# A change to a kernel

A Trainium2 kernel in Tile. Each change is traced through the code before it is run; then its result is given, and at the end why.

## The inputs

From the reference program:

~~~python
D_MODEL = 1024
BATCH = 1
SEQ = 1024
DEPTH = 2
CHUNK = 64
EPS = 1e-6
GMLP_BLOCK = 128
A_HEADS = 4
A_WIDTH = D_MODEL // 2
A_HEAD_DIM = A_WIDTH // A_HEADS
POOL_WINDOWS = (2, 4, 8, 16)
B_GROUPS = len(POOL_WINDOWS)
B_WIDTH = D_MODEL // 2
B_GROUP_DIM = B_WIDTH // B_GROUPS
AB_IN_WIDTH = 2 * A_WIDTH + B_WIDTH
AB_OUT_WIDTH = A_WIDTH + B_WIDTH
RWKV_HEAD_DIM = 64
RWKV_HEADS = D_MODEL // RWKV_HEAD_DIM
DECAY_RANK = max(32, round(1.8 * D_MODEL ** 0.5 / 32) * 32)
AAA_RANK = max(32, round(1.8 * D_MODEL ** 0.5 / 32) * 32)
MV_RANK = max(32, round(1.3 * D_MODEL ** 0.5 / 32) * 32)
GATE_RANK = max(32, round(0.6 * D_MODEL ** 0.8 / 32) * 32)
GN_EPS = 64e-5
FFN_HIDDEN = ((8 * D_MODEL // 3 + 255) // 256) * 256
N_EVEN = (DEPTH + 1) // 2
N_ODD = DEPTH // 2
kernel_name = "hybrid_gmlp_pool_rwkv7_stream_encoder"
~~~

The reference program's inputs, by name, type and shape:

~~~text
x: float32 [1, 1024, 1024]
mix_norm: float32 [2, 1024]
ffn_norm: float32 [2, 1024]
final_norm: float32 [1024]
ab_w_in: float32 [1, 1024, 1536]
ab_w_out: float32 [1, 1024, 1024]
sgu_gain: float32 [1, 512]
sgu_w_s: float32 [1, 4, 128, 128]
sgu_bias: float32 [1, 4, 128]
pool_w: float32 [1, 4, 128, 128]
pool_scale: float32 [1, 512]
rwkv_mu: float32 [1, 6, 1024]
rwkv_w_r: float32 [1, 1024, 1024]
rwkv_w_k: float32 [1, 1024, 1024]
rwkv_w_v: float32 [1, 1024, 1024]
rwkv_w_o: float32 [1, 1024, 1024]
rwkv_w0: float32 [1, 1024]
rwkv_w1: float32 [1, 1024, 64]
rwkv_w2: float32 [1, 64, 1024]
rwkv_a0: float32 [1, 1024]
rwkv_a1: float32 [1, 1024, 64]
rwkv_a2: float32 [1, 64, 1024]
rwkv_g1: float32 [1, 1024, 160]
rwkv_g2: float32 [1, 160, 1024]
rwkv_k_k: float32 [1, 1024]
rwkv_k_a: float32 [1, 1024]
rwkv_r_k: float32 [1, 16, 64]
rwkv_ln_w: float32 [1, 1024]
rwkv_ln_b: float32 [1, 1024]
rwkv_v0: float32 [0, 1024]
rwkv_v1: float32 [0, 1024, 32]
rwkv_v2: float32 [0, 32, 1024]
ffn_w_gate: float32 [2, 1024, 2816]
ffn_w_up: float32 [2, 1024, 2816]
ffn_w_down: float32 [2, 2816, 1024]
~~~

## The kernel

This version passes the check below. Parts that the changes do not touch are left out, as marked.

~~~python
import math
from contextlib import ExitStack
import concourse.bass as bass
import concourse.tile as tile
from concourse import mybir
from concourse.masks import make_identity
from concourse._compat import with_exitstack
F32 = mybir.dt.float32
F32R = mybir.dt.float32r
AF = mybir.ActivationFunctionType
ALU = mybir.AluOpType
PSUM = bass.MemoryType.PSUM
DRAM = bass.MemoryType.DRAM
P = 128
D = 1024
T = 1024
KT = D // P
HT = 512
# ... lines 19 to 31 left out
LATER = (4, 5, 6, 7, 8, 9, 10)
# ... lines 33 to 41 left out
):
    nc = tc.nc
    act, dve, pool, pe, sp = nc.scalar, nc.vector, nc.gpsimd, nc.tensor, nc.sync
# ... lines 45 to 49 left out
        def tile(self, shape, dt, **kw):
            n = math.prod(shape[1:])
            if n % 64 == 0:
                return self.pl.tile(shape, dt, **kw)
            t = self.pl.tile([shape[0], n + -n % 64], dt, **kw)[:, :n]
            if len(shape) == 3:
                t = t.rearrange("p (a b) -> p a b", b=shape[2])
            elif len(shape) == 4:
                t = t.rearrange("p (a b c) -> p a b c", b=shape[2], c=shape[3])
            return t
    def open_pool(**kw):
        es = ExitStack()
        pl = es.enter_context(tc.tile_pool(reuse_waits="tile", **kw))
        return pl if kw["name"].startswith("wp") else Lines(pl), es
# ... lines 64 to 66 left out
    wst = Lines(ctx.enter_context(tc.tile_pool(name="wst", bufs=3, side="left")))
    dram = ctx.enter_context(tc.tile_pool(name="dram", bufs=1, space=DRAM))
# ... lines 69 to 82 left out
    acts, dests, splits, makes = set(), {}, {}, {}
    def push(key, parts, view=lambda t: t, dest=None):
        plan.append((key, parts, view, dest))
    def load_at(i):
# ... lines 87 to 90 left out
        raw = wst.tile([P, D], F32, tag="raw", name="raw")
# ... lines 92 to 96 left out
    def split_at(i):
# ... lines 98 to 102 left out
        key, _, view, dest = plan[i]
# ... lines 104 to 106 left out
        raw = raws[i]
        to = (dest or whl)()
        if to is None:
            return
        hi, lo = to
        splits.get(key[0], lambda i, *t: split(*t))(key[1], view(raw), view(hi), view(lo))
        ready[i] = hi, lo
    def take(key):
        i = pos[0]
        assert plan[i][0] == key, (plan[i][0], key)
        pos[0] += 1
        split_at(i)
        load_at(i + 1)
        if i + 1 in raws:
            load_at(i + 2)
        split_at(i + 1)
        return ready.pop(i)
    def split(src, hi, lo, eng=None):
        act.activation(hi, src, AF.Copy)
        (eng or dve).tensor_tensor(out=lo, in0=src, in1=hi.bitcast(F32), op=ALU.subtract)
    rows = [slice(0, 64), slice(64, 128)]
    def stack(los):
        def go(n, src, dst, _):
            act.activation(dst, src, AF.Copy)
            r = los[n]
            dve.tensor_tensor(out=dst[r], in0=src[r], in1=dst[r].bitcast(F32), op=ALU.subtract)
# ... lines 133 to 139 left out
    def colblk(w, m, n=P):
        return [(
            lambda raw: raw.rearrange("p (k m) -> p k m", m=P)[:, :, :n],
            w[:, m : m + n].rearrange("(k p) m -> p k m", p=P),
        )]
# ... lines 145 to 165 left out
        for gi, g in enumerate(groups):
# ... lines 167 to 204 left out
    def push_proj(h, nxt=None):
# ... lines 206 to 221 left out
    def push_act(key, src, n=HT):
        acts.add(key)
        for i in range(4):
            yield push((key, i), [(lambda raw: raw.rearrange("p (k t) -> p k t", k=2)[:, :, :n], src[:, 2 * i : 2 * i + 2, :n])],
                 lambda t: t.rearrange("p (k t) -> p k t", k=2)[:, :, :n], dest=lambda i=i: dests[key](i))
# ... lines 227 to 232 left out
    while D0A[-1][-1] < 21:
        f = D0A[-1][-1] + 1
        D0A.append(list(range(f, f + 2 + len(D0A) % 2)))
# ... lines 236 to 238 left out
    hm_d = [dram.tile([P, KT, HT], F32, name=f"hm_d{h}") for h in range(2)]
    hid_d = [dram.tile([P, 22, 2, HT], F32, name=f"hid_d{h}") for h in range(2)]
    wa_d = [dram.tile([P, D], F32, name=f"wa_d{n}") for n in range(2)]
    y_d = [dram.tile([P, KT, HT], F32, name=f"y_d{h}") for h in range(2)]
    h_d = {(h, i): dram.tile([P, KT, HT], F32, name=f"h_d{h}{i}") for h in range(2) for i in range(2)}
    n_d = [dram.tile([P, KT, HT], F32, name=f"n_d{h}") for h in range(2)]
    def push_beside(h, events):
        for i, e in enumerate(events):
# ... lines 247 to 251 left out
    def push_o(h):
        w = rwkv_w_o[0].rearrange("(q a r d) m -> a r d q m", a=2, r=2, d=64)
        return [
            lambda m=m: push(("o", h, m), [
                (lambda raw, a=a, r=r: raw.rearrange("p (q r m) -> p q r m", r=2, m=P)[a * 64 : a * 64 + 64, :, r, :],
# ... lines 257 to 262 left out
    def push_pair(l, i, n, j):
        return colblk((ffn_w_gate, ffn_w_up)[n][l], (2 * i + j) * P)
    FRONT = [(i, 2 * i + j, n, False) for i in PLAIN for j in range(2) for n in range(2)]
    FRONT += [(i, 2 * i, n, True) for i, n in mats(FIRST)]
    for i, f, n, _ in FRONT:
        push(("first", f, n), push_pair(0, i, n, f % 2))
    for i, n in mats(PORDER):
        for j in range(2):
            push((f"full{j}", i, n), push_pair(0, i, n, j))
    def push_d(l, h, groups):
        for g in groups:
            for f in g:
                push(("d", l, h, f), rowblk(ffn_w_down[l], f * P), dest=lambda f=f: dests.get((h, f), lambda: None)())
# ... lines 276 to 281 left out
        e()
    push_d(0, 1, D0B[1])
    o_first = push_o(0)
    o_first[0]()
    push_beside(1, [lambda: None] + o_first[1:] + push_f(1, 0, G1A[0]))
    push_proj(1, ("n1", n_d[1]))
    hid1_d = [dram.tile([P, 22, 2, HT], F32, name=f"hid1_d{h}") for h in range(2)]
    hs_d = [dram.tile([P, KT, HT], F32, name=f"hs_d{h}") for h in range(2)]
    nb_d = dram.tile([P, KT, HT], F32, name="nb_d")
# ... lines 291 to 297 stand in the diff
            next(between, None)
            next(between, None)
    for e in ffn_events(TAIL, True):
        if e == ("d", TAIL[-1]):
            push_units(UNITS[:AHEAD_IN])
        if e[0] != "d":
            push_ffn_event(1, 0, *e)
    push_units(UNITS[AHEAD_IN : AHEAD_IN + 2])
    for go in push_o(1):
        go()
    push_units(UNITS[AHEAD_IN + 2 :])
    for f in range(2 * LATER[0]):
        for kind in "gu":
            push_ffn_event(1, 1, kind, f)
    makes["Full0"] = lambda i: None
# ... lines 313 to 321 stand in the diff
    xlp, xlp_es = open_pool(name="xl0", bufs=1, side="left")
    actp, actp_es = open_pool(name="act0", bufs=1, side="left")
    hb_pool, hb_es = open_pool(name="hb", bufs=1, side="left")
    ha_pool, ha_es = open_pool(name="ha", bufs=1, side="left")
    hB = hb_pool.tile([P, KT, HT], F32, name="hB")
    hA = ha_pool.tile([P, KT, HT], F32, name="hA")
    H = [hA, hB]
    psum = {}
    def open_psum(name, tags):
        es = ExitStack()
        pl = es.enter_context(tc.tile_pool(name=name, bufs=1, space=PSUM, reuse_waits="tile"))
# ... lines 333 to 337 left out
    def mmt():
        return pst("mm")
    def auxt():
        return pst("aux")
    FULL = {"mm": ("mm", 8)}
    DENSE = {"mm": ("mm", 5), "aux": ("aux", 3)}
    MIXED = {"mm": ("mm", 3), "aux": ("sm", 4), "sm": ("sm", 4)}
    PROJ = {"mm": ("mm", 3), "aux": ("aux", 4), "bo": ("bo", 1)}
    ps_es = open_psum("psd0", DENSE)
    def hsl(h):
        return slice(h * HT, (h + 1) * HT)
    newest = [None]
    def mm3(o, whi, wlo, xhi, xlo, first, last):
        pe.matmul(o, whi, xhi, start=first, stop=False)
        pe.matmul(o, whi, xlo, start=False, stop=False)
        newest[0] = pe.matmul(o, wlo, xhi, start=False, stop=last).ins
    def rsqrt(t):
        pool.tensor_tensor(out=t, in0=t, in1=mhalf[:, : t.shape[1]], op=ALU.pow)
    def norm_sums(h):
        acc = nt.tile([P, HT], F32, tag="nacc", bufs=1, name="nacc")
        act.activation(acc, H[h][:, 0, :], AF.Square)
        for k in range(1, KT):
            sq = nt.tile([P, HT], F32, tag="nsq", bufs=2, name="nsq")
            act.activation(sq, H[h][:, k, :], AF.Square)
            dve.tensor_tensor(out=acc, in0=acc, in1=sq, op=ALU.add)
        return acc
    def running_sums(h):
        acc = []
        def add(m):
            if not acc:
                acc.append(nt.tile([P, HT], F32, tag="nacc", bufs=1, name="nacc"))
            sq = nt.tile([P, HT], F32, tag="nsq", bufs=2, name="nsq") if m else acc[0]
            act.activation(sq, H[h][:, m, :], AF.Square)
# ... lines 371 to 380 left out
    def norm_rows(ms, scale=1.0):
        rs = ns.tile([P, 4], F32, tag="nrs", bufs=2, name="nrs")
        dve.tensor_scalar(out=rs, in0=ms, scalar1=scale, scalar2=EPS, op0=ALU.mult, op1=ALU.add)
        rsqrt(rs)
        dg = nt.tile([P, 4, P], F32, tag="nsq", bufs=2, name="ndg")
# ... lines 386 to 394 left out
        return [(pool_[i] if type(pool_) is tuple else pool_).tile([P, KT, n], F32R, tag=t, name=t) for i, t in enumerate(("ahi", "alo"))]
    def norm_split(h, c0, pool_, spill=None, b=None, extra=None):
        if b is None:
            b = norm_scale(h)
        hi, lo = act_tiles(pool_)
# ... lines 400 to 411 left out
        dests[key] = lambda i: [t[:, 2 * i : 2 * i + 2, :].rearrange("p k t -> p (k t)") for t in tiles]
# ... lines 413 to 417 left out
    def dense_steps(o, whi, wlo, xhi, xlo):
        wh, wl = v3(whi), v3(wlo)
# ... lines 420 to 424 left out
        for _ in dense_steps(*args):
            pass
    def residual(m, h, o):
        dve.tensor_tensor(out=H[h][:, m, :], in0=H[h][:, m, :], in1=o, op=ALU.add)
# ... lines 429 to 488 left out
        hn.append(norm_split(h, C_MIX, (xlp, actp)[h], b=norm_rows(xss[:, h * 4 : h * 4 + 4], 1.0 / D)))
# ... lines 490 to 509 left out
            sq = nt.tile([P, HT], F32, tag="nsq", bufs=2, name="vsq")
# ... lines 511 to 555 left out
    for m in ORD_Z:
# ... lines 557 to 559 left out
        prev = None
        for h in range(2):
# ... lines 562 to 575 left out
            prev = zp
# ... lines 577 to 588 left out
            dve.scalar_tensor_tensor(
                out=zq, in0=s[:, 16:], scalar=1.0 / win, in1=zp[:, 16:], op0=ALU.mult, op1=ALU.subtract,
            )
            pooled.append((g, zq))
    for m in range(4):
        whi, wlo = take(("in", m))
        for h in range(2):
            o = mmt()
# ... lines 597 to 603 left out
    for h in range(2):
        hi, lo = act_tiles((xlp, actp)[h])
        ys.append((hi, lo))
        for k in (4, 5, 6, 7, 0, 1, 2, 3):
            src = zt[k - 4, h] if k >= 4 else mx[:, k, hsl(h)]
            act.activation(hi[:, k, :], src, AF.Copy)
            dve.tensor_tensor(out=lo[:, k, :], in0=src, in1=hi[:, k, :].bitcast(F32), op=ALU.subtract)
    KORD = (4, 5, 6, 7, 0, 1, 2, 3)
    def out_steps(w, xs, h, m, kord, after=None):
        wh, wl = v3(w[0]), v3(w[1])
        o = mmt()
        for i, k in enumerate(kord):
            mm3(o, wh[:, k, :], wl[:, k, :], xs[0][:, k, :], xs[1][:, k, :], i == 0, i == KT - 1)
            if i % FINE == FINE - 1 and i < KT - 1:
                yield FINE / KT
        residual(m, h, o)
        if after is not None:
            after(m)
        yield FINE / KT
    for h in range(2):
        acc, add = running_sums(h)
        def after(m):
            sp.dma_start(hm_d[h][:, m, :], H[h][:, m, :])
            add(m)
        for m in range(KT):
            for _ in out_steps(take(("out", h, m)), ys[h], h, m, KORD, after):
                pass
        if h == 0:
            hnA = norm_split(0, C_FFN, xlp, b=norm_bcast(acc[0]))
    l0_es.close()
    ha_es.close()
    def quarter(o, w, x, start):
        wh, wl = v3(w[0]), v3(w[1])
        for k in range(4):
            st = start and k == 0
            pe.matmul(o, wh[:, k, :], x[0][:, k, :], start=st, stop=False, skip_group_check=True)
            pe.matmul(o, wh[:, k, :], x[1][:, k, :], start=False, stop=False, skip_group_check=True)
            pe.matmul(o, wl[:, k, :], x[0][:, k, :], start=False, stop=k == 3, skip_group_check=True)
# ... lines 642 to 648 stand in the diff
    def first_steps(blocks, hn, fp, key="first", to=hid_d, lean=False, between=iter(())):
        b11, b21 = (parts_of(hn, slice(k, k + 4)) for k in (0, 4))
        sg, prev = {}, []
        def small_(tag):
            return fp.tile([P, HT], F32, tag="sg" if lean else tag, bufs=2, name=tag)
        def second(i, f, n, w, o):
            quarter(o, parts_of(w, HI), b21, False)
            if n == 0:
                sg[f] = small_("t2")
                act.activation(sg[f], o, AF.Silu)
            else:
# ... lines 660 to 665 stand in the diff
                        sp.dma_start(to[0][:, f, j], ts[j].bitcast(F32))
                else:
                    save_hidden(fp, 0, f, s, to)
        for i, f, n, kept in blocks:
            w = take((key, f if key == "first" else i, n))
            o = mmt()
            quarter(o, parts_of(w, LO), b11, True)
            if kept:
                t = small_("t1")
                act.activation(t, o, AF.Copy)
                sp.dma_start(p1_d[:, 2 * i + n, :], t)
            next(between, None)
            yield 0.5
            if prev:
                second(*prev.pop())
                yield 0.5
            next(between, None)
            prev.append((i, f, n, w, o))
        second(*prev.pop())
        yield 0.5
    def full_steps(blocks, kept, x, fp, wp, key="full", to=hid_d, pair_of=None):
# ... lines 687 to 693 stand in the diff
            dve.tensor_tensor(out=s2, in0=s1, in1=a11, op=sub)
            b = whl()
            split(s2, *parts_of(b, HI))
            split(s1, *parts_of(b, LO))
            d = parts_of(whl(), LO) if pair_of else [wp.tile([P, HT], F32R, tag=t, bufs=1, name=t) for t in ("s3hi", "s3lo")]
            split(s3, *d)
            dve.tensor_tensor(out=s4, in0=a12, in1=s2, op=sub)
            c = pair_of(i) if pair_of else [wp.tile([P, D], F32R, tag=t, bufs=2, name=t) for t in ("chi", "clo")]
            split(a22, *parts_of(c, LO))
            split(s4, *parts_of(c, HI))
            return b, c, d
        def weights0(i):
            if plan[i][0][1] in kept:
                return None
            w = whl()
# ... lines 709 to 714 stand in the diff
        def finish(i, n, j, s, psum=None):
            if n == 0:
                act.activation(s, s if psum is None else psum, AF.Silu)
                gates[i, j] = s
            else:
                dve.tensor_tensor(out=s, in0=gates.pop((i, j)), in1=s if psum is None else psum, op=ALU.mult)
                save_hidden(fp, j % 2, 2 * i + j // 2, s, to)
        for i, n in blocks:
            k = i in kept
            a = mmt()
            w = take((key + "0", i, n))
            if not k:
                quarter(a, parts_of(w, LO), x["b11"], True)
                t1 = tile_("t1")
                act.activation(t1, a, AF.Copy)
                yield 0.5
                o = mmt()
                quarter(o, parts_of(w, HI), x["b21"], True)
                dve.tensor_tensor(out=t1, in0=t1, in1=o, op=ALU.add)
                finish(i, n, 0, t1)
                yield 0.5
            b, c, d = take((key + "1", i, n))
            quarter(a, parts_of(b, HI), x["t2"], k)
            yield 0.5
            if prev:
                prev[0]()
                yield 0.5
            if k:
                t1 = tile_("t1")
                sp.dma_start(t1, p1_d[:, 2 * i + n, :])
            def now(t, k=k, a=a, t1=t1):
                if k:
                    dve.tensor_tensor(out=t, in0=t1, in1=a, op=ALU.add)
                else:
                    act.activation(t, a, AF.Copy)
            u2, u3 = tile_("t2"), tile_("t3")
            now(u2)
            o = mmt()
            quarter(o, parts_of(b, LO), x["t1"], True)
            yield 0.5
            if prev:
                prev[1]()
                yield 0.5
            quarter(a, d, x["t3"], False)
# ... lines 759 to 762 left out
            def last(i=i, n=n, k=k, a=a, t1=t1, c=c, now=now):
                quarter(a, parts_of(c, LO), x["t4"], False)
                if k:
                    now(t1)
                    finish(i, n, 2, t1)
                else:
                    finish(i, n, 2, tile_("t4"), a)
            def last2(i=i, n=n, o=o, u2=u2, c=c):
                quarter(o, parts_of(c, HI), x["b22"], False)
                dve.tensor_tensor(out=u2, in0=u2, in1=o, op=ALU.add)
                finish(i, n, 1, u2)
            prev = last, last2
        for go in prev:
            go()
            yield 0.5
    def down_steps(h, groups, wslot, hslot, ahead=True, after=None, between=iter(()), at={}, first={}, loaded=None):
        held, loaded = {}, [] if loaded is None else loaded
# ... lines 780 to 790 left out
        def steps():
            for gi, g in enumerate(groups):
                load(g)
                wd = {f: take(("d", 0, h, f)) for f in g}
# ... lines 795 to 798 left out
                for m in range(KT):
                    o = mmt()
                    ms = slice(m * P, (m + 1) * P)
# ... lines 802 to 813 left out
    def slots_of(fp, nw, nh):
        return (
            lambda f: (fp.tile([P, D], F32R, tag="dhi", bufs=nw, name="dhi"), fp.tile([P, D], F32R, tag="dlo", bufs=nw, name="dlo")),
            lambda f: fp.tile([P, 2, HT], F32R, tag="hd", bufs=nh, name="hd"),
        )
    def ffn(l, h, hn, fp, groups=GROUPS, last=False, nd=3, after=None, between=iter(()), early=False, then={}):
        dests["d"] = lambda: (fp.tile([P, D], F32R, tag="wdhi", bufs=nd, name="wdhi"),
                              fp.tile([P, D], F32R, tag="wdlo", bufs=nd, name="wdlo"))
        sg, hid, turned, wd = {}, {}, [], {}
        for kind, f in ffn_events(groups, early):
# ... lines 824 to 837 left out
            elif kind == "u":
# ... lines 839 to 843 left out
                hi = fp.tile([P, HT], F32R, tag="hidhi", bufs=nd, name="hidhi")
                lo = fp.tile([P, HT], F32R, tag="hidlo", bufs=nd, name="hidlo")
# ... lines 846 to 852 left out
            else:
# ... lines 854 to 859 left out
                for m in range(KT):
                    o = mmt()
                    ms = slice(m * P, (m + 1) * P)
# ... lines 863 to 868 left out
    def beside(h, gen, weights, parts, at=()):
        side, lowrank, gate = parts
        at = {} if not at else dict([at])
# ... lines 872 to 898 left out
    def exhaust(gen):
        for _ in gen:
            pass
# ... lines 902 to 907 left out
    def drive(dense_gen, side_gen=None, ratio=1.0, over=None):
        due, left = 0.0, side_gen is not None
        def step():
            with tc.high_priority(offset=AHEAD):
                return next(side_gen, None)
        for weight in dense_gen:
            due += ratio * weight
            while left and due > 0.0:
                cost = step()
                if cost is None:
                    left = False
                    if over is not None:
                        over.append(True)
                else:
                    due -= cost
        while left:
            left = step() is not None
# ... lines 925 to 938 left out
    def dense2(o, whi, wlo, xs, n=P, between=()):
        wh, wl = v3(whi), v3(wlo)
# ... lines 941 to 946 left out
    def scale_wa1():
        raw = [wst.tile([P, D], F32, tag="raw", name="wa1") for _ in range(2)]
# ... lines 949 to 971 left out
    def project_gate(h, hn1, kp, xlp, ring):
# ... lines 973 to 981 left out
        def lowrank():
# ... lines 983 to 989 left out
            t = nt.tile([P, HT], F32, tag="nsq", bufs=2, name="low")
            act.activation(t[0:64], o[0:64], AF.Tanh)
            act.activation(t[64:128], o[64:128], AF.Copy)
            lo = tile_of("twlo")
            for n, tag in enumerate(("tw", "ta")):
                hi = tile_of(tag)
# ... lines 996 to 999 left out
        xs = []
# ... lines 1001 to 1005 left out
                t = nt.tile([P, HT], F32, tag="nsq", bufs=2, name="gt")
# ... lines 1007 to 1022 left out
    def mix_steps(hn1, i, res, tiles, kp):
        def low(k, t, hi, lo):
            dve.tensor_tensor(out=lo, in0=t, in1=hi.bitcast(F32), op=ALU.subtract)
        prev = None
        for k in range(KT):
# ... lines 1028 to 1033 left out
            hi, lo = tiles(k)
# ... lines 1035 to 1037 left out
            prev = k, t, hi, lo
# ... lines 1039 to 1045 left out
        def tmp(tag, bufs=1, shape=None, dt=F32):
# ... lines 1047 to 1057 left out
        g2b, _ = take(("g2b", 0, h))
# ... lines 1059 to 1072 left out
        twa, low = (keep["tw"], keep["ta"]), (twlo, talo)
# ... lines 1074 to 1081 left out
        prev = None
# ... lines 1083 to 1127 left out
                t = nt.tile([P, HT], F32, tag="nsq", bufs=2, name="n2")[:32, :P]
# ... lines 1129 to 1223 left out
        xs = []
# ... lines 1225 to 1265 left out
    def invert(h, p0, iat, tmp):
# ... lines 1267 to 1283 left out
        to = xi0_d[h][p0 : p0 + 4].rearrange("p r q i x -> (p r) q i x")
# ... lines 1285 to 1287 left out
        to = xi_d[h][p0 : p0 + 4].rearrange("p r c q i x -> (p r c) q i x")
# ... lines 1289 to 1300 left out
    def recur(h, wp, stream, ratio, end):
        def wt(tag, bufs, shape):
            if tag in late_used:
                return late_used.pop(tag)
            return wp.tile(shape, F32, tag=tag, bufs=bufs, name=tag)
# ... lines 1306 to 1314 left out
        S, Q, last = [wt("S", 2, [P, 8, 64])], {}, []
# ... lines 1316 to 1345 left out
        def gram(c, q):
            ar, bk, _, gt, _ = C[c]
# ... lines 1348 to 1382 left out
        def below2(c, w1):
            XT = C[c][4]
# ... lines 1385 to 1398 left out
        def own(c, S0):
            ar, _, uv, gt, _ = C[c]
# ... lines 1401 to 1405 left out
            Q = wt("Q", 1, [P, 8, 64])
# ... lines 1407 to 1409 left out
        def burst(c, bkt, w1, own0=None):
            ar, _, uv, gt, XT = C[c]
# ... lines 1412 to 1414 left out
            Q = own(c, S0) if own0 is None else own0
# ... lines 1416 to 1482 left out
        turned, chain, pieces, open_ = [], [None], [], [0]
# ... lines 1484 to 1488 left out
        def post(jj):
# ... lines 1490 to 1536 left out
            def turn_out():
                for q in range(2):
# ... lines 1539 to 1546 left out
                    for i in range(4):
                        m = q * 4 + i
                        g, to = (t.rearrange("p (c t) -> p c t", c=2) for t in (gch[:, m, :], end(m) if jj == 3 else gch[:, m, :]))
# ... lines 1550 to 1565 left out
        last.append(newest[0])
# ... lines 1567 to 1572 left out
        if h == 0:
# ... lines 1574 to 1579 left out
            last.append(newest[0])
        w1 = below(0)
        yield 2.0
        for c in range(8):
# ... lines 1584 to 1587 left out
            bkt, w1 = yield from burst(c, bkt, w1, None if c else own0)
            if c < 7 or not h:
                yield BURST
        for _ in pieces[0]:
            yield 0.3
        if h:
            yield 3.4 * ratio
            last.append(newest[0])
        turned.pop()()
        yield 1.0
    early_o = {}
    def ends_of(pool_, tag):
        def end(m):
            if m % 4 == 0:
                end.tiles.append(pool_.tile([P, 4, P], F32, tag=tag, bufs=2, name="yend"))
# ... lines 1603 to 1605 left out
    def split_end(ys, ends):
        with tc.high_priority(offset=AHEAD):
            for q, t in enumerate(ends):
                split(t, *(y[:, 4 * q : 4 * q + 4, HT - P :] for y in ys))
    def split_y(yl, ys):
        for q in range(4):
            qs = slice(2 * q, 2 * q + 2)
            split(yl[:, qs, :], *(t[:, qs, : HT - P] for t in ys))
            yield
    def with_first():
        early_o[0] = take(("o", 0, 0))
        yield from split_y(yl, ys)
        split_end(ys, end_a.tiles)
    def out_proj(h, ys, after=None):
        for m in range(KT):
# ... lines 1621 to 1634 stand in the diff
                js = slice(j * P, (j + 1) * P)
                (xh, xl), (wh, wl) = hid[fs[i]], wd[fs[i]]
                for q in range(2):
                    if i == 0:
                        os_[j, q] = mmt()
                    o, qs = os_[j, q], slice(q * HT, (q + 1) * HT)
                    pe.matmul(o, xh[:, js], wh[:, qs], start=i == 0, stop=False)
                    pe.matmul(o, xh[:, js], wl[:, qs], start=False, stop=False)
                    pe.matmul(o, xl[:, js], wh[:, qs], start=False, stop=i == 1)
            products(0, 0)
            products(1, 0)
            for j in range(4):
# ... lines 1647 to 1652 stand in the diff
                    qs = slice(q * HT, (q + 1) * HT)
                    dve.tensor_tensor(out=t[:, qs], in0=t[:, qs], in1=os_[j, q], op=ALU.add)
# ... lines 1655 to 1661 stand in the diff
                rsqrt(r)
                act.activation(u, u, AF.Copy, scale=r)
                dve.scalar_tensor_tensor(
                    out=t[:, q0], in0=t[:, q0], scalar=r, in1=fgb[:, q0], op0=ALU.mult, op1=ALU.mult
                )
                rs = slice((h * 4 + j) * P, (h * 4 + j + 1) * P)
                act.dma_start(out[rs, q1], u)
                sp.dma_start(out[rs, q0], t[:, q0])
        yield 2.0
    def reload(pool_, h, src):
        H[h] = pool_.tile([P, KT, HT], F32, tag="h", name="h")
        sp.dma_start(H[h], src)
    def in_pieces(pool_, h, src):
        H[h] = pool_.tile([P, KT, HT], F32, tag="h", name="h")
        def go():
            for ks in (slice(0, 2), slice(2, KT)):
                i = sp.dma_start(H[h][:, ks, :], src[:, ks, :])
            return i.ins
        return go
    xt, xt_es = open_pool(name="xt", bufs=1, side="right")
    f, f_es = open_pool(name="ffn0", bufs=1, side="right")
    rp, rp_es = open_pool(name="rp", bufs=1, side="left")
    x1 = act_tiles(actp)
    x2 = [xt.tile([P, 12, HT], F32R, tag=t, name=t) for t in ("xhi", "xlo")]
    x = {"b11": parts_of(hnA, slice(0, 4)), "b21": parts_of(hnA, slice(4, 8))}
    x.update(t1=parts_of(x1, slice(0, 4)), b22=parts_of(x1, slice(4, 8)))
    x.update((f"t{2 + i}", parts_of(x2, slice(4 * i, 4 * i + 4))) for i in range(3))
    def combine(bc_):
        sub = ALU.subtract
        def new():
            return rp.tile([P, HT], F32, tag="rt", bufs=3, name="rt")
        def keep(t, to, k):
            split(t, *(y[:, k, :] for y in x[to]))
        for k in range(4):
            b12, b22 = (nt.tile([P, HT], F32, tag="nsq", bufs=2, name="hn") for _ in range(2))
            for m, t in ((k, b12), (k + 4, b22)):
                dve.scalar_tensor_tensor(
                    out=t, in0=H[1][:, m, :], scalar=col(C_FFN + m), in1=bc_, op0=ALU.mult, op1=ALU.mult
                )
                sp.dma_start(n_d[0][:, m, :], t)
            (b11h, b11l), (b21h, b21l) = ([y[:, k, :].bitcast(F32) for y in x[n]] for n in ("b11", "b21"))
            keep(b22, "b22", k)
            yield 1.0
            t1 = new()
            dve.tensor_tensor(out=t1, in0=b12, in1=b11h, op=sub)
            dve.tensor_tensor(out=t1, in0=t1, in1=b11l, op=sub)
            keep(t1, "t1", k)
            yield 1.0
            t2 = new()
            dve.tensor_tensor(out=t2, in0=b22, in1=t1, op=sub)
            keep(t2, "t2", k)
            t3 = new()
            dve.tensor_tensor(out=t3, in0=b22, in1=b12, op=sub)
            keep(t3, "t3", k)
            yield 1.0
            t4 = new()
            dve.tensor_tensor(out=t4, in0=b21h, in1=t2, op=sub)
            dve.tensor_tensor(out=t4, in0=t4, in1=b21l, op=ALU.add)
            keep(t4, "t4", k)
            yield 1.0
    drive(first_steps(FRONT, hnA, f), combine(norm_bcast(acc[0])), 1.6)
    for e in (rp_es, hb_es, ps_es):
        e.close()
    ps_es = open_psum("psf0", FULL)
    wp, wp_es = open_pool(name="wp", bufs=1, side="left")
    low, first = [], {}
# ... lines 1728 to 1737 left out
    dests.update(((0, f), lambda f=f: lw(f)) for f in D0A[0])
    none = nt.tile([P, HT], F32, tag="nsq", bufs=2, name="hn")
# ... lines 1740 to 1755 left out
    ps_es = open_psum("psd0b", DENSE)
    hb_pool, hb_es = open_pool(name="hb0", bufs=1, side="left")
    f, f_es = open_pool(name="ffn0d", bufs=1, side="left")
    ha_pool, ha_es = open_pool(name="ha0", bufs=1, side="left")
    wslot, hslot = slots_of(f, 4, 4)
# ... lines 1761 to 1773 left out
    for h, pl in ((0, ha_pool), (1, hb_pool)):
        H[h] = pl.tile([P, KT, HT], F32, tag="h", name="h")
# ... lines 1776 to 1792 left out
    def early(key, name, es):
        def go():
            es.close()
            a, nxt["a_es"] = open_pool(name=name, bufs=1, side="left")
            nxt["a"], nxt["hn"] = a, open_act(key, a)
        return go
    nxt = {}
    ps_es = open_psum("psp0", PROJ)
# ... lines 1801 to 1804 left out
    ps_es = open_psum("psm0", MIXED)
    yhi, yhi_es = open_pool(name="y0hi", bufs=1, side="left")
    end_a = ends_of(yhi, "yend")
    hb_pool, hb_es = open_pool(name="hb1", bufs=1, side="left")
    wp, wp_es = open_pool(name="wp0", bufs=1, side="left")
    f, f_es = open_pool(name="ffn1", bufs=1, side="right")
    _, hslot = slots_of(f, 0, 2)
# ... lines 1812 to 1815 left out
    side = recur(0, wp, in_pieces(hb_pool, 1, h_d[1, 0]), 6.2, end_a)
# ... lines 1817 to 1835 left out
    ps_es = open_psum("psd1", DENSE)
    hn1 = project_norm(1, np_)
    H[0] = H[1]
    for k in range(0, KT, 2):
        sp.dma_start(H[0][:, k : k + 2, :], h_d[0, 0][:, k : k + 2, :])
    f, f_es = open_pool(name="ffn1b", bufs=1, side="right")
# ... lines 1842 to 1845 left out
        sq = sums if m == 0 else nt.tile([P, HT], F32, tag="nsq", bufs=2, name="nsq")
# ... lines 1847 to 1850 left out
    def blocks():
        yield from out_proj(0, ys, sums_a)
        yield from ffn(1, 0, hnA, f, G1A[0], nd=2, after=spill_a)
    def norm_a(gate):
        got = []
# ... lines 1856 to 1870 left out
    ps_es = open_psum("psp1", PROJ)
# ... lines 1872 to 1875 left out
    ps_es = open_psum("psm1", MIXED)
    wp, wp_es = open_pool(name="wp1", bufs=1, side="left")
    hp, hp_es = open_pool(name="ha2", bufs=1, side="left")
    f, f_es = open_pool(name="ffn2", bufs=1, side="right")
    hnA = nxt["hn"]
    end_b = ends_of(nt, "nsq")
    all_units = [(i, 2 * i, n, True) for i, n in UNITS]
    dense_a = ffn(
        1, 0, hnA, f, TAIL, early=True, after=lambda m: sp.dma_start(hs_d[0][:, m, :], H[0][:, m, :]),
        then={TAIL[-1][-1]: lambda: first_steps(all_units[:AHEAD_IN], hnA, f, "first1", hid1_d, True)},
    )
    drive(dense_a, recur(1, wp, in_pieces(hp, 0, h_d[0, 1]), RATIO, end_b), RATIO)
    for e in (hp_es, wp_es, f_es, ps_es):
        e.close()
    ps_es = open_psum("psd2", DENSE)
    f, f_es = open_pool(name="ffn3", bufs=1, side="right")
    xb, xb_es = open_pool(name="xb", bufs=1, side="left")
    xa, xa_es = open_pool(name="xa", bufs=1, side="left")
    b, b_es = open_pool(name="act3", bufs=1, side="left")
    hb_pool, hb_es = open_pool(name="hb2", bufs=1, side="left")
    reload(hb_pool, 1, h_d[1, 1])
    xb.tile([P, KT, HT], F32R, tag="ahi", name="ahi")
    yl = xb.tile([P, KT, HT], F32R, tag="alo", name="yl").bitcast(F32)[:, :, : HT - P]
    for k in range(0, KT, 4):
        pool.dma_start(yl[:, k : k + 4, :], y_d[1][:, k : k + 4, : HT - P])
    ys = act_tiles(xa)
    got_y = split_y(yl, ys)
    exhaust(first_steps(all_units[AHEAD_IN : AHEAD_IN + 2], hnA, f, "first1", hid1_d, between=got_y))
    exhaust(got_y)
    split_end(ys, end_b.tiles)
    acc, add = running_sums(1)
    def after_b(m):
        sp.dma_start(hs_d[1][:, m, :], H[1][:, m, :])
        add(m)
    exhaust(out_proj(1, ys, after_b))
    x = {n: [b.tile([P, 4, HT], F32R, tag=n + t, name=n + t) for t in ("hi", "lo")] for n in ("b12", "b22")}
    def norm_b(bc_):
        for m in range(KT):
            t = nt.tile([P, HT], F32, tag="nsq", bufs=2, name="hn")
            dve.scalar_tensor_tensor(
                out=t, in0=H[1][:, m, :], scalar=col(C_FFN + 8 + m), in1=bc_, op0=ALU.mult, op1=ALU.mult
            )
            split(t, *(y[:, m % 4, :] for y in x["b12" if m < 4 else "b22"]))
            sp.dma_start(nb_d[:, m, :], t)
            yield 1.0
    drive(first_steps(all_units[AHEAD_IN + 2 :], hnA, f, "first1", hid1_d), norm_b(norm_bcast(acc[0])), 2.0)
    hb_es.close()
    rp, rp_es = open_pool(name="rp1", bufs=1, side="left")
    for pl, ns_ in ((xa, ("t1", "t2")), (xb, ("t3", "t4"))):
        ts = act_tiles(pl)
        x.update((n, parts_of(ts, slice(4 * j, 4 * j + 4))) for j, n in enumerate(ns_))
    def combine1():
# ... lines 1928 to 1931 left out
        def put(name, k, a, b):
            t = rp.tile([P, HT], F32, tag="rt", bufs=4, name="rt")
            dve.tensor_tensor(out=t, in0=a, in1=b, op=ALU.subtract)
            split(t, *(y[:, k, :] for y in x[name]))
            return t
        for k in range(4):
            b12, b11, b22, b21 = (row(src, m) for src, m in ((nb_d, k), (n_d[1], k), (nb_d, k + 4), (n_d[1], k + 4)))
            t1 = put("t1", k, b12, b11)
            yield 1.0
            t2 = put("t2", k, b22, t1)
            yield 1.0
            put("t3", k, b22, b12)
            yield 1.0
# ... lines 1945 to 1951 stand in the diff
                quarter(o, parts_of(w, LO), x["b12"], True)
                yield 0.5
                quarter(o, parts_of(w, HI), x["b22"], False)
                if kind == "g":
                    s = f.tile([P, HT], F32, tag="t2", bufs=2, name="sg")
                    act.activation(s, o, AF.Silu)
                else:
                    dve.tensor_tensor(out=s, in0=s, in1=o, op=ALU.mult)
                    save_hidden(f, 1, fd, s, hid1_d)
                yield 0.5
    drive(plain_b(), combine1(), 1.0)
    for e in (rp_es, f_es, ps_es):
        e.close()
    ps_es = open_psum("psf1", FULL)
    wp, wp_es = open_pool(name="wp2", bufs=1, side="left")
    f, f_es = open_pool(name="ffn4", bufs=1, side="right")
    low = act_tiles(nxt["a"])
# ... lines 1969 to 2032 stand in the diff
    "pool_w", "pool_scale", "rwkv_mu", "rwkv_w_r", "rwkv_w_k", "rwkv_w_v", "rwkv_w_o", "rwkv_w0", "rwkv_w1",
    "rwkv_w2", "rwkv_a0", "rwkv_a1", "rwkv_a2", "rwkv_g1", "rwkv_g2", "rwkv_k_k", "rwkv_k_a", "rwkv_r_k",
    "rwkv_ln_w", "rwkv_ln_b", "ffn_w_gate", "ffn_w_up", "ffn_w_down",
]
_OUTS = [((1, 1024, 1024), "float32")]
def kernel(**inputs):
    import numpy as _np
    import concourse.bacc as _bacc
    import concourse.tile as _tile
    from concourse import mybir as _mybir
    from concourse.bass_utils import run_bass_kernel_spmd as _run
    nc = _bacc.Bacc("TRN2", target_bir_lowering=False, num_devices=1)
    arrays, args = {}, []
    for name in _INS:
        a = _np.ascontiguousarray(inputs[name])
        arrays[f"in_{name}_dram"] = a
        args.append(nc.dram_tensor(f"in_{name}_dram", a.shape, _mybir.dt.from_np(a.dtype), kind="ExternalInput").ap())
    for i, (shape, dtype) in enumerate(_OUTS):
        dt = _mybir.dt.from_np(_np.dtype(dtype))
        args.append(nc.dram_tensor(f"out_{i}_dram", shape, dt, kind="ExternalOutput").ap())
# ... lines 2053 to 2056 left out
~~~

## The check

Each version is built for the chip and then run in the instruction-level simulator with its race detector on. The run must end, and the outputs must be finite and agree with the reference within bounds. A version can fail by a data race, a semaphore race, a deadlock, NaN or inf, wrong values, a read of memory that it has not written, or a refusal by the build. The simulator fills memory that was never written with NaN and refuses most reads of bytes that still belong to an earlier tile. Tile gives a tile its slot at its first write; tiles of one tag take their slots in the order in which the code first writes them, while other ready work may be reordered; a deadlock over slots is found when the kernel is built. The race detector takes semaphore waits and drains, with what follows from them, as order. Queue order serves between TensorE's matmuls and transposes, except in the row-tile case below; on another engine it does not order a compute instruction's write after an earlier compute instruction's read, whatever the distance. It also counts as data races, when nothing orders them, two engines on one PSUM bank and 32-partition quadrant, reads included; two matmuls from different row tiles of one tiling mode into one bank and quadrant; and two Pool instructions in which different Q7 cores both read or both write the same 16 partitions, the cores being counted from each operand's start partition. A wait on an engine's compute instruction covers its earlier compute instructions. Most reads of SBUF or PSUM bytes last written under another tensor's name are refused, padding included.

## Change 1, to the kernel above

~~~diff
--- before.py
+++ after.py
@@ -291,7 +291,10 @@
     p1_d = dram.tile([P, 2 * PAIRS, HT], F32, name="p1_d")
     UNITS = mats(LATER)
     TAIL = groups_to(2, 2 * LATER[0])
-    GD = [[2 * i, 2 * i + 1] for i in LATER[:-1] + tuple(range(LATER[0])) + LATER[-1:]]
+    F4 = 2 * LATER[0]
+    assert F4 == 8
+    EARLY_D, LATE_D, END_D = ([2 * i, 2 * i + 1] for i in (LATER[4], LATER[5], LATER[6]))
+    hf_d = [dram.tile([P, 8, HT], F32, name=f"hf_d{h}") for h in range(2)]
     def push_units(units, between=iter(())):
         for i, n in units:
             push(("first1", i, n), push_pair(1, i, n, 0))
@@ -313,9 +316,21 @@
     for i, n in UNITS:
         for j in range(2):
             push((f"Full{j}", i, n), push_pair(1, i, n, j))
-    for g in GD:
+    def push_down(g):
         for f in g:
             push(("D", f), rowblk(ffn_w_down[1], f * P), dest=lambda f=f: dests.get(("D", f), lambda: None)())
+    push_down(EARLY_D)
+    for f in range(0, F4, 4):
+        for i in range(4):
+            push(("DB", f, i), [(
+                lambda raw: raw.rearrange("p (k c) -> p k c", k=4),
+                ffn_w_down[1][f * P : (f + 4) * P, i * 2 * P : (i + 1) * 2 * P].rearrange("(k p) c -> p k c", p=P),
+            )])
+    for i in range(4):
+        for j in range(2):
+            push((f"Dn{j}", i), colblk(ffn_w_down[1][F4 * P : (F4 + 8) * P], (2 * i + j) * P))
+    push_down(LATE_D)
+    push_down(END_D)
     ns = ctx.enter_context(tc.tile_pool(name="ns", bufs=1, side="right"))
     ns.tile([P, 40], F32, name="rest")
     nt = Lines(ctx.enter_context(tc.tile_pool(name="nt", bufs=1, side="left")))
@@ -642,7 +657,13 @@
     def parts_of(t, *cols):
         return [x[(slice(None), *cols)] for x in t]
     LO, HI = slice(0, HT), slice(HT, D)
+    def keep_hidden(h, f, s, to):
+        if to is hid1_d and F4 <= f < F4 + 8:
+            sp.dma_start(hf_d[h][:, f - F4], s)
     def save_hidden(fp, h, f, s, to=hid_d):
+        keep_hidden(h, f, s, to)
+        if to is hid1_d and h and F4 <= f < F4 + 4:
+            return
         t = fp.tile([P, 2, HT], F32R, tag="hid", bufs=2, name="hid")
         split(s, t[:, 0, :], t[:, 1, :])
         sp.dma_start(to[h][:, f], t.bitcast(F32))
@@ -660,6 +681,7 @@
                 s = sg.pop(f)
                 dve.tensor_tensor(out=s, in0=s, in1=o, op=ALU.mult)
                 if lean:
+                    keep_hidden(0, f, s, to)
                     ts = [fp.tile([P, HT], F32R, tag=t, bufs=3, name=t) for t in ("hidhi", "hidlo")]
                     split(s, *ts)
                     for j in range(2):
@@ -687,7 +709,7 @@
         sub = ALU.subtract
         def weights(i):
             (a11, a12), (a21, a22) = ((raws[j][:, LO], raws[j][:, HI]) for j in (i - 1, i))
-            s3 = wp.tile([P, HT], F32, tag="s3", bufs=1, name="s3")
+            s3 = wp.tile([P, HT], F32, tag="s3" if wp is not nt else "nsq", bufs=1 if wp is not nt else 2, name="s3")
             dve.tensor_tensor(out=s3, in0=a11, in1=a21, op=sub)
             s1, s2, s4 = a21, a11, a12
             dve.tensor_tensor(out=s1, in0=a21, in1=a22, op=ALU.add)
@@ -709,6 +731,8 @@
             split(raws[i], *w)
             return w
         makes[key + "0"], makes[key + "1"] = weights0, weights
+        if blocks is None:
+            return
         gates, prev = {}, None
         def tile_(tag):
             return fp.tile([P, HT], F32, tag=tag, bufs=2, name=tag)
@@ -1621,14 +1645,14 @@
             w = early_o.pop(h) if m == 0 and h in early_o else take(("o", h, m))
             yield from out_steps(w, ys, h, m, range(KT), after)
     def turn(h, j):
-        t = fin_pool.tile([P, D], F32, tag="turn", bufs=8, name="turn")
+        t = turn_tiles.pop(0)
         for q in range(2):
             o = auxt()
             for jj in range(4):
                 pe.transpose(o[:, jj * P : (jj + 1) * P], H[h][:, q * 4 + jj, j * P : (j + 1) * P], ident)
             act.activation(t[:, q * HT : (q + 1) * HT], o, AF.Copy)
         return t
-    def final_down(h, fs, wd, hid, turned):
+    def final_down(h, fs, wd, hid, turned, spare, turn_next):
         with tc.manual_schedule(engines={mybir.EngineType.PE}):
             os_ = {}
             def products(j, i):
@@ -1647,6 +1671,8 @@
                 if j > 1:
                     products(j, 0)
                 products(j, 1)
+                if j:
+                    turn_next()
                 t = turned[j]
                 ss = ns.tile([P, 2], F32, tag="fss", bufs=4, name="fss")
                 for q in range(2):
@@ -1655,7 +1681,7 @@
                     sq = nt.tile([P, HT], F32, tag="nsq", bufs=2, name="fsq")
                     act.activation(sq, t[:, qs], AF.Square, scale=D**-0.5, accum_out=ss[:, q : q + 1])
                 q0, q1 = slice(0, HT), slice(HT, D)
-                u = fin_pool.tile([P, HT], F32, tag="u", bufs=2, name="u")
+                u = spare[j % 2]
                 pool.tensor_tensor(out=u, in0=t[:, q1], in1=fgb[:, q1], op=ALU.mult)
                 r = ss[:, 0:1]
                 dve.tensor_scalar(out=r, in0=r, scalar1=ss[:, 1:2], scalar2=EPS, op0=ALU.add, op1=ALU.add)
@@ -1945,7 +1971,7 @@
             put("t4", k, b21, t2)
             yield 1.0
     def plain_b():
-        for fd in range(2 * LATER[0]):
+        for fd in range(F4):
             for kind in "gu":
                 w = take((kind, 1, 1, fd))
                 o = mmt()
@@ -1969,64 +1995,154 @@
     H[0] = low[0][:, :, :].bitcast(F32)
     for k in range(0, KT, 4):
         sp.dma_start(H[0][:, k : k + 4, :], hs_d[0][:, k : k + 4, :])
-    held, n_c = {}, [0]
+    H[1] = None
+    n_c = [0]
     cs = [b.tile([P, 4, HT], F32R, tag="b12" + t, name="c" + t) for t in ("hi", "lo")]
     def pair_of(i):
         n_c[0] ^= 2
         return [t[:, n_c[0] : n_c[0] + 2, :].rearrange("p a b -> p (a b)") for t in cs]
-    for fd in GD[0]:
+    for fd in EARLY_D + LATE_D:
         dests["D", fd] = whl
-    def halves_of(gi):
-        return (0, 1) if GD[gi][0] >= 2 * LATER[0] else (1,)
-    def load_hid(gi, slot):
-        for j, fd in enumerate(GD[gi]):
-            for h in halves_of(gi):
-                held[h, fd] = slot() if gi else low[1][:, 4 * h + 2 * j : 4 * h + 2 * j + 2, :]
-                sp.dma_start(held[h, fd].bitcast(F32), hid1_d[h][:, fd])
+    def load_pair(g):
+        for j, fd in enumerate(g):
+            for h in range(2):
+                t = low[1][:, 4 * h + 2 * j : 4 * h + 2 * j + 2, :]
+                held[h, fd] = t[:, 0, :], t[:, 1, :]
+                sp.dma_start(t.bitcast(F32), hid1_d[h][:, fd])
+    def load_four(to, h, f0, n=4, at=0):
+        for j in range(2):
+            sp.dma_start(to[j][:, at : at + n, :].bitcast(F32), hid1_d[h][:, f0 : f0 + n, j])
+    held = {}
     steps = full_steps(UNITS, LATER, x, f, wp, "Full", hid1_d, pair_of)
     for i, _ in enumerate(steps):
         if i == 5 * len(UNITS) - 12:
-            load_hid(0, None)
-    for e in (wp_es, f_es, b_es, xa_es, xb_es, ps_es):
+            load_pair(EARLY_D)
+    for e in (wp_es, f_es, ps_es):
         e.close()
     ps_es = open_psum("psd3", DENSE)
     hb_pool, hb_es = open_pool(name="hb3", bufs=1, side="left")
-    fin_pool, fin_es = open_pool(name="fin", bufs=1, side="left")
-    f, f_es = open_pool(name="ffn5", bufs=1, side="right")
+    xd, xd_es = open_pool(name="xd", bufs=1, side="left")
     reload(hb_pool, 1, hs_d[1])
-    fgb = fin_pool.tile([P, D], F32, name="fgb")
+    x["b11"] = parts_of([low[1], low[1]], slice(0, 4))[:1] + parts_of([low[1]], slice(4, 8))
+    x["b21"] = [xd.tile([P, 4, HT], F32R, tag=t, name="d" + t) for t in ("hi", "lo")]
+    for f0, n in ((0, "b21"), (4, "b22")):
+        load_four(x[n], 1, f0)
+    for _ in full_steps(None, (), x, None, nt, "Dn", None, pair_of):
+        pass
+    def pair_downs(g, after=None):
+        wd = {fd: take(("D", fd)) for fd in g}
+        for h in range(2):
+            for m in range(KT):
+                o = mmt()
+                ms = slice(m * P, (m + 1) * P)
+                for i, fd in enumerate(g):
+                    mm3(o, wd[fd][0][:, ms], wd[fd][1][:, ms], *held[h, fd], i == 0, i == 1)
+                residual(m, h, o)
+                if after is not None:
+                    after(h, m)
+                yield 0.25
+    def four_downs(f0, xs):
+        for i in range(4):
+            wh, wl = (t.rearrange("p (k c) -> p k c", k=4) for t in take(("DB", f0, i)))
+            for j in range(2):
+                js = slice(j * P, (j + 1) * P)
+                o = mmt()
+                for k in range(4):
+                    mm3(o, wh[:, k, js], wl[:, k, js], xs[0][:, k, :], xs[1][:, k, :], k == 0, k == 3)
+                residual(2 * i + j, 1, o)
+                yield 0.5
+    def early_downs():
+        yield from pair_downs(EARLY_D)
+        load_four(x["b11"], 0, F4)
+        yield from four_downs(0, x["b21"])
+        load_four(x["b21"], 0, F4 + 4)
+        yield from four_downs(4, x["b22"])
+        load_four(x["b22"], 1, F4 + 4)
+    def combine2():
+        def put(name, k, a, b):
+            t = nt.tile([P, HT], F32, tag="nsq", bufs=2, name="ht")
+            dve.tensor_tensor(out=t, in0=a, in1=b, op=ALU.subtract)
+            split(t, *(y[:, k, :] for y in x[name]))
+            return t
+        def rows_of(k):
+            ts = [c[:, 2 * (k % 2) + q, :].bitcast(F32) for c in cs for q in range(2)]
+            for t, (h, kk) in zip(ts, ((1, k), (0, k), (1, k + 4), (0, k + 4))):
+                sp.dma_start(t, hf_d[h][:, kk])
+            return ts
+        got = [rows_of(0)]
+        for k in range(4):
+            b12, b11, b22, b21 = got.pop()
+            if k < 3:
+                got.append(rows_of(k + 1))
+            t1 = put("t1", k, b12, b11)
+            yield 1.0
+            t2 = put("t2", k, b22, t1)
+            yield 1.0
+            put("t4", k, b21, t2)
+            yield 1.0
+            put("t3", k, b22, b12)
+            yield 1.0
+    def eight_downs():
+        prev = None
+        for i in range(4):
+            a = mmt()
+            w = take(("Dn0", i))
+            quarter(a, parts_of(w, LO), x["b11"], True)
+            residual(2 * i, 0, a)
+            o = mmt()
+            quarter(o, parts_of(w, HI), x["b21"], True)
+            residual(2 * i, 0, o)
+            if i == 3:
+                load_pair(LATE_D)
+                for h in range(2):
+                    load_four(x["b21"], h, END_D[0], 2, 2 * h)
+            b_, c, d = take(("Dn1", i))
+            quarter(a, parts_of(b_, HI), x["t2"], False)
+            residual(2 * i, 1, a)
+            if prev:
+                prev[0]()
+            o = mmt()
+            quarter(o, parts_of(b_, LO), x["t1"], True)
+            if prev:
+                prev[1]()
+            quarter(a, d, x["t3"], False)
+            residual(2 * i + 1, 1, a)
+            residual(2 * i + 1, 1, o)
+            def last(i=i, a=a, c=c):
+                quarter(a, parts_of(c, LO), x["t4"], False)
+                residual(2 * i + 1, 0, a)
+            def last2(i=i, o=o, c=c):
+                quarter(o, parts_of(c, HI), x["b22"], False)
+                residual(2 * i, 1, o)
+            prev = last, last2
+        for go in prev:
+            go()
+    drive(early_downs(), combine2(), 2.0)
+    eight_downs()
+    turn_tiles = []
+    for t in ("ahi", "alo"):
+        t = xa.tile([P, KT, HT], F32, tag=t, name="turn")
+        turn_tiles.extend(t[:, 2 * j : 2 * j + 2, :].rearrange("p a b -> p (a b)") for j in range(4))
+    tw, tf = xb.tile([P, KT, HT], F32R, tag="ahi", name="wend"), xb.tile([P, KT, HT], F32, tag="alo", name="fend")
+    for j, fd in enumerate(END_D):
+        dests["D", fd] = lambda j=j: [tw[:, 4 * j + 2 * i : 4 * j + 2 * i + 2, :].rearrange("p a b -> p (a b)") for i in range(2)]
+    fgb = tf[:, 0:2, :].rearrange("p a b -> p (a b)")
+    spare = [tf[:, 2 + j, :] for j in range(2)]
     act.dma_start(fgb, final_norm.partition_broadcast(P))
-    wslot, _ = slots_of(f, 4, 4)
-    hslot = lambda: f.tile([P, 2, HT], F32R, tag="hd", bufs=8, name="hd")
-    for g in GD[1:]:
-        for fd in g:
-            dests["D", fd] = lambda fd=fd: wslot(fd)
-    def last_downs():
-        turned, wd = {0: [], 1: []}, {}
-        for gi, g in enumerate(GD):
-            for fd in g:
-                wd[fd] = take(("D", fd))
-            if gi + 1 < len(GD):
-                load_hid(gi + 1, hslot)
-            if gi + 1 == len(GD):
-                break
-            for h in halves_of(gi):
-                for m in range(KT):
-                    o = mmt()
-                    ms = slice(m * P, (m + 1) * P)
-                    for i, fd in enumerate(g):
-                        hd = held[h, fd]
-                        mm3(o, wd[fd][0][:, ms], wd[fd][1][:, ms], hd[:, 0, :], hd[:, 1, :], i == 0, i == 1)
-                    residual(m, h, o)
-                    if gi == len(GD) - 2 and m % 2:
-                        turned[0].append(turn(0, m // 2))
-        for h in range(2):
-            hid = {fd: (held[h, fd][:, 0, :], held[h, fd][:, 1, :]) for fd in g}
+    turned = {0: [], 1: []}
+    def turn_a(h, m):
+        if h and m % 2:
+            turned[0].append(turn(0, m // 2))
+    exhaust(pair_downs(LATE_D, turn_a))
+    wd = {fd: take(("D", fd)) for fd in END_D}
+    for h in range(2):
+        hid = {fd: tuple(t[:, 2 * h + j, :] for t in x["b21"]) for j, fd in enumerate(END_D)}
+        def turn_next(h=h):
             if h == 0:
-                turned[1].extend(turn(1, j) for j in range(4))
-            yield from final_down(h, g, wd, hid, turned[h])
-    exhaust(last_downs())
-    for e in (fin_es, hb_es, nxt["a_es"], f_es, ps_es):
+                for j in range(len(turned[1]), min(4, len(turned[1]) + 2)):
+                    turned[1].append(turn(1, j))
+        exhaust(final_down(h, END_D, wd, hid, turned[h], spare, turn_next))
+    for e in (xd_es, hb_es, b_es, xa_es, xb_es, nxt["a_es"], ps_es):
         e.close()
 _INS = [
     "x", "mix_norm", "ffn_norm", "final_norm", "ab_w_in", "ab_w_out", "sgu_gain", "sgu_w_s", "sgu_bias",
~~~

### Trace

1. Hunks in order.
 - `GD` becomes `F4 = 8`, `EARLY_D`=[16,17], `LATE_D`=[18,19], `END_D`=[20,21], plus DRAM `hf_d[0..1]`, each [P,8,HT].
 - The plan gains D 16,17, then `DB` (f=0,4; i=0..3), `Dn0/Dn1` (i=0..3), D 18,19, D 20,21.
 - `keep_hidden` stores f 8..15 in `hf_d`; `save_hidden` skips `hid1_d[1]` for f 8..11. The lean path also calls `keep_hidden`.
 - `weights`: `s3` may come from `nt`, tag "nsq". `full_steps` returns early for `blocks is None`.
 - `turn` pops `turn_tiles`; `final_down` takes `spare` and `turn_next`.
 - `plain_b` uses `F4`.
 - The tail is rewritten: pool `xd`, `load_pair`, `load_four`, `four_downs`, `combine2`, `eight_downs`, and reuse of `xa`/`xb` for the ending.

2. Does the plan order match the takes? After the last `Full1`, `pair_downs(EARLY_D)` takes 16,17; `four_downs(0)` takes DB(0,0..3); `four_downs(4)` takes DB(4,0..3); `eight_downs` takes Dn0,Dn1 for i=0..3; then 18,19; then 20,21. These equal the pushes. `take` splits one entry ahead, so Dn0(0) is split at DB(4,3); `makes["Dn0"]` was set before by exhausting `full_steps(None, ...)`. Entry 20 is split at the take of 19, after `dests["D", fd]` for `END_D` is set. Closed.

3. Who writes what the loads read? LATER is 4..10, so pairs cover f 8..21. For even f and h=0, `first_steps` writes `hid1_d[0]` (lean or not); `finish` writes j=1 (h1,2i), j=2 (h0,2i+1) and, by the index formula, j=3 (h1,2i+1), whose lines 759 to 762 are left out. `plain_b` writes `hid1_d[1]` f 0..7. The skipped entries are h1, f 8..11. Reads: `load_four(x["b21"],1,0)` and `(x["b22"],1,4)` cover f 0..7; `(b11,0,8)` and `(b21,0,12)` cover h0 8..15; `(b22,1,12)` covers h1 12..15; the pairs cover 16..21. Nothing reads h1 8..11 from `hid1_d`; these come from `hf_d[1][:, 0..3]`, kept before the `return`. `hf_d[0]` even f come from `first_steps`, where the lean branch has its own `keep_hidden`. No unwritten read.

4. Is the seven-product algebra right? A11,A12 are the K halves of output block 2i, A21,A22 of 2i+1; b11,b21 are h0 and b12,b22 h1, which `combine2` loads as (1,k),(0,k),(1,k+4),(0,k+4). t1=b12-b11, t2=b22-t1, t3=b22-b12, t4=b21-t2. In `eight_downs`: a=A11·b11 is added to (2i,0), o=A12·b21 as well: complete. Then a+=S2·t2, added to (2i,1). o=S1·t1; a+=S3·t3; both added to (2i+1,1): complete. `last`: a+=A22·t4 to (2i+1,0): complete. `last2`: o+=S4·b22 to (2i,1), giving U2+P5+P3: complete. Each partial is added once. Values agree.

5. PSUM. DENSE gives mm 5 slots. Order a0,o0,p0,a1,o1,p1: the first five fit the five slots. p1 follows `prev[0]()`, the last access to a0, and o0 is finished; before a2 and o2, p0 is finished at `prev[1]()` in trip 1. Each product group has a whole bank with one `start=True`; the Trainium skill's PSUM page permits a synchronised read of a partial sum, and later matmuls without the flag add on. Tile orders residual against the next quarter by its access history. Closed.

6. Does `x["b11"]` collide with the early pair? `x["b11"]` is `low[1][:,0:4]` and `low[1][:,4:8]`; `held` for 16,17 uses the same bytes. `load_four(x["b11"],0,8)` is issued after `pair_downs(EARLY_D)`, so Tile sees reads then write. At i==3, `load_pair(LATE_D)` follows the last quarter on b11, and the `END_D` load follows the last on b21. `b21` rows 2h..2h+1 hold 20,21, read later as `2*h+j`. b22 is reloaded after `four_downs(4)`. Closed by code order plus tracked dependencies.

7. `cs` rows. `rows_of(k)` fills half k%2 with four rows; k+1 fills the other. For k=0: half 0; k=2 overwrites half 0, called at trip k=1, after all puts of k=0. `pair_of` writes cs only from Dn1 splits, first at take(Dn0,0), after `drive` ends. c(0) and c(1) sit in alternate halves; c(2) is split at take(Dn0,2), after `last`/`last2` of 0 ran in trip 1. Correct.

8. Slots of "nsq" (2): t1 slot 0, t2 slot 1, t4 slot 0 (t1 read by t2 already), t3 slot 1 (t2 read by t4). No third is live. `s3` is [P,HT] F32, same size.

9. Is `whl` a deadlock? Its depth is left out. Trip order is w,b,d,w'. Even with two slots, d waits only for w's two quarters, w' for both quarters on b, b' for d's quarter; those PE reads need nothing behind the splits. At take(17) DB(0,0) asks for a third while 16,17 are held; its wait is on PE reads and residuals that do not depend on DB(0,0), and ready work may pass it. `first_steps` likewise splits a third before reading the oldest. No printed cycle.

10. Space: a 32 + xb 32 + xa 32 + b 32 + hb3 16 + xd 16 = 160 KiB. The ffn3 phase had a 32 + xb 32 + xa 32 + b 32 + hb2 16 + ffn3 (t1 4, t2 4, hid 8) = 160 KiB. Equal, so it fits. Closing order xd,hb,b,xa,xb,a is the reverse of opening on the left.

11. The ending. `turn_tiles`: two [P,8,512] tiles give eight [P,1024] views; four pops for each half. `turn(0,j)` runs in the h=1 loop after all H[0] residuals. `turn_next` at j=1 makes turns 0,1 and at j=2 turns 2,3, so four exist before the second `final_down`. Under PE manual order, transposes wait only on aux copies by ACT into free views; no cycle with the mm banks. `fgb` is tf rows 0:2, `spare` rows 2 and 3: disjoint. Reuse of spare[0] at j=2 is a tracked write after the output DMA's read. tw holds hi/lo of 20 in rows 0..3 and of 21 in 4..7.

12. Legality: GpSimd touches only SBUF (u, t, fgb); the residual has one PSUM input; DMAs have matching shapes ([P,4,HT] against `hid1_d[h][:, f0:f0+4, j]`).

13. Forecast: nothing found fails. The riskiest new access is the reload of b11/b21 at i==3 over operands of the product; the quarters placed before it in code close it. The remaining doubt is the hidden `whl` depth and scheduling of slots.

Verdict before the run: it passes the check (chance of passing: 84 in 100).

### Result

The version passed the check. It also gave the right result on a Trainium2 chip.

## Why change 1 passed

A near version produced NaN or inf:

~~~text
NonfiniteError: hid1_d1_90 has 131072 nan elements, 100%
~~~

From that version to this one:

~~~diff
--- before.py
+++ after.py
@@ -294,5 +294,5 @@
     F4 = 2 * LATER[0]
     assert F4 == 8
-    EARLY_D, LATE_D, END_D = ([2 * i, 2 * i + 1] for i in (LATER[5], LATER[4], LATER[6]))
+    EARLY_D, LATE_D, END_D = ([2 * i, 2 * i + 1] for i in (LATER[4], LATER[5], LATER[6]))
     hf_d = [dram.tile([P, 8, HT], F32, name=f"hf_d{h}") for h in range(2)]
     def push_units(units, between=iter(())):
~~~

The place that the near version broke was `load_pair(EARLY_D)`, issued while `full_steps` is still producing hidden blocks, at `if i == 5 * len(UNITS) - 12:`. Code order decides: a DRAM read coded before its write has no write to wait on. The line that keeps it right is `EARLY_D, LATE_D, END_D = (... (LATER[4], LATER[5], LATER[6]))`, making `EARLY_D` [16,17].

If `mats` gives gate then up for each pair (left out), `UNITS` has 14 units and the load comes at index 58 of 70 yields. Counting one yield in the left-out lines, as the factor 5 implies, that is the first yield of unit 12, pair 10's gate. Pair 8's last saves ran during unit 10. Pair 9's up unit, unit 11, still has `last` and `last2` pending; these save (h0, f 19) and (h1, f 18).

The near version's `EARLY_D` is [18,19]. `load_pair` reads f 18 of h0, written long before by `first_steps`, then f 18 of h1, not yet written. The message fits: `hid1_d1_90` and 131072 = 128·2·512 elements, one `hid1_d[1][:, fd]` block, 100% NaN. The exact f is likely, as the message names only the tensor. The NaN fill is the checker's rule; a chip would read whatever that DRAM held before (not run).

The trace in hindsight. The forecast was right, but the timing that the near version broke was never tested. Step 3 matched writers to readers by index only and closed with "No unwritten read", without placing `load_pair(EARLY_D)` against the pending `last` and `last2`. Step 7 is false in "`pair_of` writes cs only from Dn1 splits": `full_steps(UNITS, ...)` is also given `pair_of`, so Full1 splits write `cs` too, though before `combine2` loads its rows. Step 11's "transposes wait only on aux copies" leaves out the DVE residuals that last write `H[1]`, which the transposes read; these are coded earlier, so no cycle follows. The other counts stand: 160 KiB in step 10, the seven products in step 4. Steps 3, 5 and 9 lean on left-out lines (the j=3 save, `open_psum`, the depth of `whl`); the pass settles the doubt over `whl` for the build.

To carry over. When a prefetch from a DRAM buffer sits inside a software-pipelined producer, count the yields and check that every block it reads was saved in code before that point, including saves deferred to the next unit's `prev` calls.
